# A change to a kernel

A Trainium2 kernel in raw Bass. Each change is traced through the code before it is run; then its result is given, and at the end why.

## The inputs

From the reference program:

~~~python
D_MODEL = 1024
BATCH = 1
SEQ = 512
DEPTH = 1
POOL_WINDOWS = (2, 4, 8, 16)
POOL_GROUPS = len(POOL_WINDOWS)
POOL_WIDTH = D_MODEL // 2
POOL_GW = POOL_WIDTH // POOL_GROUPS
N_HEADS = 16
HEAD_DIM = 64
N_KV_GROUPS = 2
HPG = N_HEADS // N_KV_GROUPS
NSA_WIDTH = N_HEADS * HEAD_DIM
KV_WIDTH = N_KV_GROUPS * HEAD_DIM
CMP_LEN = 32
CMP_STRIDE = 16
CMP_HIDDEN = 256
SEL_BLOCK = 64
N_SEL = 16
WINDOW = 512
Q_BLOCK = 64
SEL_BONUS = 1e4
NEG_INF = -1e30
ROPE_THETA = 10000.0
D_FF = 4 * D_MODEL
RMS_EPS = 1e-6
IN_SIZES = (POOL_WIDTH, NSA_WIDTH, KV_WIDTH, KV_WIDTH, KV_WIDTH, KV_WIDTH, KV_WIDTH, KV_WIDTH, 3 * N_HEADS, 2 * D_MODEL)
N_IN = sum(IN_SIZES)
IN_SPLITS = tuple(int(v) for v in np.cumsum(IN_SIZES)[:-1])
N_FOX_HEADS = 8
N_SB_HEADS = 8
FOX_WIDTH = N_FOX_HEADS * HEAD_DIM
SB_WIDTH = N_SB_HEADS * HEAD_DIM
N_GROUPS = 4
EXPERTS_PER_GROUP = 4
N_EXPERTS = N_GROUPS * EXPERTS_PER_GROUP
TOP_K_EXPERTS = 2
D_FF_EXPERT = D_MODEL // 2
Q_BLOCK_2 = 128
N_MOD = 6
def setup_inputs(seed=0):
    out = dict(first_inputs(seed))
    for name, value in second_inputs(seed + 1).items():
        if name != "x":
            out[name + "_2"] = value
    return out
def setup_inputs(seed=0):
    import zlib
    import numpy as np
    out = dict(_drawn_inputs(seed))
    spreads = {}
    factors = {'pe_k': 8.0,
     'pe_v': 2.815,
     'ada_b_2': 3.143,
     'norm1_g_2': 8.0,
     'b_forget_2': 8.0,
     'norm2_g_2': 4.841,
     'router_group_b_2': 64.0,
     'router_expert_b_2': 8.0,
     'final_g_2': 7.649}
    for name, (base, spread) in spreads.items():
        noise = np.random.default_rng([zlib.crc32(name.encode()), seed]).standard_normal(out[name].shape)
        drawn = base * np.exp(spread * noise) if base else spread * noise
        out[name] = jnp.asarray(drawn.astype(out[name].dtype))
    for name, factor in factors.items():
        out[name] = (out[name] * factor).astype(out[name].dtype)
    return out
~~~

## The kernel

This version passes the check below. Parts that the changes do not touch are left out, as marked.

~~~python
from contextlib import ExitStack
import numpy as np
import concourse.bass as bass
from concourse import mybir
F32 = mybir.dt.float32
F32R = mybir.dt.float32r
BF16 = mybir.dt.bfloat16
I32 = mybir.dt.int32
U32 = mybir.dt.uint32
ALU = mybir.AluOpType
ACT = mybir.ActivationFunctionType
AX = mybir.AxisListType.X
S = 512
D = 1024
# ... lines 15 to 32 left out
    def up(self, *keys):
        self.n += self.step
        for k in keys:
            self.at[k] = self.n
        return self.sem, self.step
# ... lines 38 to 59 left out
        self.ring, self.last = {}, [None] * 8
    def take(self, key, banks):
        self.ring[banks] = self.ring.get(banks, 0) + 1
        i = banks[self.ring[banks] % len(banks)]
        self.bank[key], self.prev[key] = i, self.last[i]
        self.last[i] = key
        return self.aps[i]
# ... lines 67 to 98 left out
    for name, us in (("w2_qa", (0, 1, 2, 3)), ("w2_ka", (0, 1, 2, 3)), ("w2_qb", (0,)),
                     ("w2_va", (0, 1, 2, 3)), ("w2_qb", (1, 2, 3)), ("w2_kb", (0, 1, 2, 3)), ("w2_ga", (0,)),
                     ("w2_vb", (0, 1, 2, 3)), ("w2_ga", (1, 2, 3))):
# ... lines 102 to 108 left out
    for u0, u1 in ((0, 16), (16, NUNIT)):
# ... lines 110 to 122 left out
def build_program(nc, t, ctx):
    def sb(name, shape, dt=F32):
        return ctx.enter_context(nc.sbuf_tensor(name, shape, dt))
    def mark(name, step=1):
        m = Mark(ctx.enter_context(nc.semaphore(name)), step)
        marks.append(m)
        return m
    marks = []
    RS = sb("RS", [128, NSPL, 2, 1024], F32R)
    RH = sb("RH", [128, 2, 8, S], F32R)
# ... lines 133 to 138 left out
    PB = sb("PB", [128, 2, 1280])
    TB = sb("TB", [128, 3, 1280])
# ... lines 141 to 143 left out
    TMP = sb("TMP", [128, 4, S])
    identf = sb("identf", [128, 128])
    rotT = sb("rotT", [128, 128])
    onesf = sb("onesf", [128, 128])
    sltm = sb("sltm", [128, 128])
    identb = sb("identb", [128, 128], BF16)
    maskb = sb("maskb", [128, 128], BF16)
    maskt = sb("maskt", [128, 128], BF16)
    trib = sb("trib", [128, 128], BF16)
    onesb = sb("onesb", [128, 128], BF16)
    vecs = sb("vecs", [128, 64])
    modt = sb("modt", [128, 48])
    gsc = sb("gsc", [128, 32])
    small = sb("small", [128, 64])
    RT = sb("RT", [128, 704])
    PE2 = sb("PE2", [128, 32])
    KCZ = sb("KCZ", [128, 4, 32])
    VBK = sb("VBK", [128, 4, 128])
    stat = sb("stat", [128, 3, 4, 4])
    MB = sb("MB", [128, 80], BF16)
    POS = sb("POS", [128, 8], U32)
    SRC = sb("SRC", [128, 16], U32)
# ... lines 166 to 172 stand in the diff
    A = mark("act_done")
    LOV = mark("dve_weights_lo")
    V = mark("dve_done")
    LOP = mark("pool_weights_lo")
    G = mark("pool_done")
    XL = [mark(f"x_landed{i}", 16) for i in range(4)]
    LD = {n: mark(f"landed_{n}", 16) for n in (
        "vecs", "onesf", "identf", "rotT", "tab", "sltm", "maskb", "maskz", "maskt", "pe2", "mcb", "cw2",
        "ctb", "wp", "ict", "mod", "modt", "adab", "nf", "fb0", "fb1", "fb2", "fb3", "rw", "rk", "io", "src", "none", "g2r", "g2b", "gfb", "shr", "shb")}
    NONE = mark("slot_table_cleared", 16)
    ZERO = mark("last_unit_rows_cleared", 16)
    LAST = [mark(f"all_rows_landed{i}", 16) for i in range(4)]
    AGAIN = mark("out_stored_again", 16)
    SCAT = mark("slot_table_written", 16)
    SLOT = mark("slot_table_landed", 16)
    HST = mark("token_rows_stored", 16)
    XS = [mark(f"unit_rows_landed{i}", 16) for i in range(2)]
    YS = [mark(f"unit_rows_stored{i}", 16) for i in range(2)]
    XE = [mark(f"extra_rows_landed{i}", 16) for i in range(2)]
    YE = [mark(f"extra_rows_stored{i}", 16) for i in range(2)]
    GAT = [mark(f"token_rows_landed{i}", 16) for i in range(4)]
    OUT = mark("out_stored", 16)
    plan, moe0, always = make_plan(t)
    IDX = {(name, u): n for n, (name, u, _) in enumerate(plan)}
# ... lines 197 to 204 left out
    before = [sum(p[0] not in ring_of for p in plan[:n]) for n in range(moe0 + 1)]
    wide = [NWIDE - 1, NWIDE - 2] + list(range(NRAW, NRAW + 7)) + [(before[moe0] + i) % NRAW for i in range(NRAW)]
    wide += [NRAW + 8, NRAW + 9, NRAW + 7, NRAW + 10, NRAW + 11]
    LANDED = [mark(f"raw_landed{i}", 16) for i in range(len(raws))]
    slot, raw_prev, held = {}, {}, {}
    spl, spl_prev, sheld, lo_by = {}, {}, {}, {}
    for n, (name, u, kind) in enumerate(plan):
# ... lines 212 to 255 left out
    def lo_half(eng, n, mark):
        s = spl[n]
        eng.wait_ge(*HI(n))
        if n == GATES:
            r, h = (a.rearrange("p (k c) -> p k c", c=128) for a in (raws[slot[n]], RS[:, s, 0, :]))
            eng.tensor_tensor(h[:, :, 64:112], r[:, :, 0:48], hif(h[:, :, 0:48]), ALU.subtract).then_inc(*mark.up(n))
            return
        eng.tensor_tensor(RS[:, s, 1, :], raws[slot[n]], hif(RS[:, s, 0, :]), ALU.subtract).then_inc(*mark.up(n))
# ... lines 264 to 274 left out
    RST, GTS = RT[:, 0:512], RT[:, 512:704]
# ... lines 276 to 297 left out
    UU, UA, UB, UC = PB[:, 0, 0:512], PB[:, 0, 512:1024], PB[:, 1, 0:512], PB[:, 1, 512:1024]
# ... lines 299 to 310 left out
    RW, RK, IO = flat(VBK[:, :, :])[:, 0:256], flat(KCZ[:, :, :])[:, 0:96], flat(VBK[:, :, :])[:, 256:384]
    SUM4 = RK[:, 64:84]
# ... lines 313 to 317 left out
    PICK = [[TMP[:, j, 128 * i:128 * i + 128] for i in range(4)] for j in (0, 3)]
    XIN1 = flat(VV[:, :, :])
    HROWS = [PB[:, 0, 0:1024], PB[:, 1, 0:1024], TB[:, 0, 0:1024], TB[:, 1, 0:1024]]
    XIN, YOUT = [PB[:, 0, 0:1024], PB[:, 1, 0:1024]], [TB[:, 0, 0:1024], TB[:, 1, 0:1024]]
# ... lines 322 to 328 stand in the diff
          [PB[:, 0, 0:1024], PB[:, 1, 0:1024]], [TB[:, 0, 0:1024], TB[:, 1, 0:1024]]]
    down14 = [raws[slot[IDX["w_down", (14, c)]]] for c in range(4)]
    OB = [down14[0:2], [flat(TMP[:, 0:2, :]), flat(TMP[:, 2:4, :])], down14[2:4], [PB[:, 0, 0:1024], PB[:, 1, 0:1024]]]
# ... lines 332 to 334 left out
    RB = (0, 1, 2, 3, 4, 5, 6)
    RG, at = {}, 0
    for name, w in (("gm", 4), ("gh", 16), ("gm2", 4), ("em", 64), ("es", 16), ("m1", 4), ("o1", 16), ("m1b", 4),
                    ("e2", 16), ("m2", 4), ("o2", 16), ("m2b", 4), ("o12", 16), ("oe0", 64), ("oe1", 64), ("rank", 80), ("xe", 16),
                    ("xa", 16), ("xi", 16), ("base", 16), ("vl", 64), ("pos", 8), ("ej", 8), ("cj", 112), ("mm", 64), ("gx", 16),
                    ("gs", 4), ("ex", 4), ("no0", 4), ("r0", 4), ("no1", 4), ("r1", 4), ("tk", 4), ("s0", 4), ("s1", 4), ("r15", 4), ("w15", 4), ("w15b", 4), ("no2", 4)):
        RG[name] = TMP[:, 1:3, :].rearrange("p a n -> p (a n)")[:, at:at + w]
        at += w
    for name in ("gh", "es", "o1", "e2", "o2", "o12", "gx"):
        RG[name] = RG[name].rearrange("p (i n) -> p i n", n=4)
# ... lines 345 to 357 left out
    def tensor(pe):
        ps.restart()
        def take(key, banks=ALL8):
            b = ps.take(key, banks)
            if ps.prev[key] is not None:
                pe.wait_ge(*freed(ps.prev[key]))
            return b
# ... lines 365 to 388 left out
        def dense_two(units, R, high, ready, banks=ALL8, between=()):
            tiles_ = [IDX[u] for u in units]
            bs = [take(u, banks) for u in units]
            for k in range(8):
                c = 128 * k
                if k in between:
                    between[k]()
                pe.wait_ge(*high(k))
                for n, b in zip(tiles_, bs):
                    wh, wl = RS[:, spl[n], 0, c:c + 128], RS[:, spl[n], 1, c:c + 128]
                    if k == 0:
                        pe.wait_ge(*HI(n))
                    pe.matmul(b[:, :], wh, R[:, 0, k, :], start=(k == 0), stop=False)
                    if k == 0:
                        pe.wait_ge(*lo(n))
                    pe.matmul(b[:, :], wl, R[:, 0, k, :], start=False, stop=False)
                pe.wait_ge(*ready(k))
                for key, n, b in zip(units, tiles_, bs):
                    last = pe.matmul(b[:, :], RS[:, spl[n], 0, c:c + 128], R[:, 1, k, :], start=False, stop=(k == 7))
                    if k == 7:
                        last.then_inc(*P.up(key, ("fed", n)))
# ... lines 410 to 435 left out
        def row_sums(key, acc, banks=ALL8):
            b = take(key, banks)
            for i in range(4):
                last = pe.matmul(b[:, i:i + 1], acc[:, 128 * i:128 * i + 128], onesf[:, 0:1], start=True, stop=True)
            last.then_inc(*P.up(key))
        def spread_sums(key, acc, banks=ALL8):
            pe.matmul(take(key, banks), onesf[:, :], acc, start=True, stop=True).then_inc(*P.up(key))
        def spread(key, ready, col, banks=ALL8):
# ... lines 444 to 466 left out
        def first_sums():
            pe.wait_ge(*LD["onesf"](0))
# ... lines 469 to 473 left out
        def compress_in():
# ... lines 475 to 477 left out
            for c in range(4):
# ... lines 479 to 481 left out
                for q in range(4):
                    lp = 4 * c + q
                    for kv in range(2):
                        last = pe.matmul(b[64 * kv:64 * kv + 62, 0:256], FP[kv][:, lp * 62:lp * 62 + 62],
                                         raws[slot[ns[kv]]][:, q * 256:q * 256 + 256], start=(lp == 0), stop=(lp == 15),
                                         skip_group_check=True)
# ... lines 488 to 559 left out
        def nsa_values(s):
            pr, br = s // 2, s % 2
            if br == 0:
# ... lines 563 to 566 left out
                pe.matmul(b[:, :], VBK[:, 2 * (pr // 4) + pr % 2, :], PC[:, pr // 2, :], start=True, stop=False,
                          skip_group_check=True)
# ... lines 569 to 571 left out
            for j in range(4):
                x, _ = TPX[j]
                for a in range(2):
                    if j < 3:
                        pe.wait_ge(*freed(("ntp", s, a, x)))
                    last = pe.matmul(b[64 * a:64 * a + 64, 128 * j:512],
                                     VV[:, br, 128 * j + 64 * (pr // 4):128 * j + 64 * (pr // 4) + 64],
                                     TB[:, a, PACK[j]:PACK[j] + 512 - 128 * j], start=False, stop=False,
                                     skip_group_check=True)
            last.then_inc(*P.up(("npv", s)))
        def gates():
# ... lines 583 to 586 left out
            for k in range(8):
                pe.matmul(b[0:112, :], RS[:, s, 0, 128 * k:128 * k + 112], RH[:, 0, k, :], start=(k == 0), stop=(k == 7),
                          skip_group_check=True)
                last = pe.matmul(b[0:48, :], RS[:, s, 0, 128 * k:128 * k + 48], RH[:, 1, k, :], start=False, stop=(k == 7),
                                 skip_group_check=True)
# ... lines 592 to 654 left out
        def modulation(J):
            b = take(("ada", J), (7,))
            pe.wait_ge(*V(("ada", 16 * J + 15)))
            for c in range(4):
                last = pe.matmul(b[32 * c:32 * c + 1, :], onesf[:, 0:1],
                                 ACC[2 * J + c // 2][:, 512 * (c % 2):512 * (c % 2) + 512], start=True, stop=True,
                                 skip_group_check=True)
            last.then_inc(*P.up(("ada", J)))
        for f in range(4):
# ... lines 664 to 673 left out
            if f == 3:
                b = take("modt", RB)
                pe.wait_ge(*LD["modt"](0))
                pe.transpose(b[:, 0:48], MT, identf[0:48, 0:48]).then_inc(*P.up("modt"))
            dense_two([("w_ff2", 8 * f), ("w_ff2", 8 * f + 1)], RH,
                      lambda k: A(("fh", 8 * f + k)),
                      lambda k: V(("ft", 8 * f + k)) if k % 2 == 0 else G(("ft", 8 * f + k)), RB)
            for m in range(2, 8):
                dense("w_ff2", 8 * f + m, RH, 0, 8, None, RB)
        def forget(ks):
            for k in ks:
                pe.wait_ge(*V(("ev", ("w_ff2", 24 + k))))
                last = pe.matmul(ps["fa"][32 * (k % 4):32 * (k % 4) + 32, :], FAW[:, 32 * k:32 * k + 32], X[:, k, :],
                                 start=(k < 4), stop=(k >= 4), skip_group_check=True)
            last.then_inc(*P.up("fa"))
        b = take(("rms", 4), RB)
        for j, (ready, acc) in enumerate(((V(("sq4", 6)), SQ2), (A(("sq4a", 7)), TMP[:, 3, :]))):
            pe.wait_ge(*ready)
            for i in range(4):
                last = pe.matmul(b[:, i:i + 1], acc[:, 128 * i:128 * i + 128], onesf[:, 0:1], start=(i == j == 0),
                                 stop=(j == 1), skip_group_check=True)
            if j == 0:
                take("fa", RB)
# ... lines 697 to 714 stand in the diff
            pe.matmul(b[0:8, :], vecs[:, V_BF + 2:V_BF + 10], FAS, start=True, stop=True).then_inc(*P.up(("w2_fa", 0)))
        def pair_scores(n):
            p = n % 4
            pe.wait_ge(*A(("ev", ("w2_qa" if n < 4 else "w2_qb", p))))
            pe.wait_ge(*A(("ev", ("w2_ka" if n < 4 else "w2_kb", p))))
            for both in ((3, 2), (0, 1)):
                for i in both:
                    x, o = NBK[i]
                    for a in range(2):
                        b = ps["pk", n, a, x] if o else take(("pk", n, a, x), RB)
                        h = slice(64 * a, 64 * a + 64)
                        pe.matmul(b[:, o:o + 128 * (i + 1)], QP[h, p, 128 * i:128 * i + 128], KP[n][h, 0:128 * (i + 1)],
                                  start=True, stop=False, skip_group_check=True)
                for i in both:
                    x, o = NBK[i]
                    for a in range(2):
                        last = pe.matmul(ps["pk", n, a, x][:, o + 128 * i:o + 128 * i + 128], identb[:, :],
                                         (maskb if n < 4 else maskt)[:, :], start=False, stop=True,
                                         skip_group_check=True)
# ... lines 734 to 749 left out
        def pair_values(n):
            b = take(("po", n), (7,))
            pe.wait_ge(*V(("ev", ("w2_va" if n < 4 else "w2_vb", 3))))
            for j in range(4):
                x, _ = TPX[j]
                for a in range(2):
# ... lines 756 to 758 left out
                    last = pe.matmul(b[64 * a:64 * a + 64, 128 * j:512], VA[j][:, h:h + 64],
                                     TB[:, a, PACK[j]:PACK[j] + 512 - 128 * j], start=(j == 0), stop=(j == 3),
                                     skip_group_check=True)
            last.then_inc(*P.up(("ppv", n), ("po", n)))
# ... lines 763 to 770 stand in the diff
        projected("w2_ka", 0, 1)
        pair_scores(0)
        projected("w2_ka", 2)
# ... lines 774 to 778 left out
        dense_rows("w2_va", RH, RB)
# ... lines 780 to 822 left out
        pe.matmul(b[:, 0:32], onesf[0:32, :], RD, start=True, stop=True).then_inc(*P.up("bias_rows"))
        dense_two([("w2_out", 0), ("w2_out", 1)], RH, lambda k: A(("mg2", k)), lambda k: V(("mg2", k)) if k % 2 == 0 else G(("mg2", k)), RB)
        for m in range(2, 8):
            dense("w2_out", m, RH, 0, 8, None, RB)
        def token_rows(i, hf, bank):
            b = take(("hr", i, hf), (bank,))
            pe.wait_ge(*A(("xg", 4 * hf + 3)))
            for k in range(4):
                pe.matmul(b[:, 128 * k:128 * k + 128], M[:, 4 * hf + k, 128 * i:128 * i + 128], identf[:, :], start=(k == 0),
                          stop=False, is_transpose=True, skip_group_check=True)
        def shifted_rows(i, hf):
# ... lines 834 to 836 left out
            pe.matmul(ps["hr", i, hf][:, :], ROOTS[:, 128 * i:128 * i + 128], SHIFTS[:, 512 * hf:512 * hf + 512], start=False, stop=True,
                      skip_group_check=True).then_inc(*P.up(("hr", i, hf)))
        b = take("logits", (7,))
        pe.wait_ge(*G("rwg"))
        for k in range(8):
            pe.wait_ge(*V(("ev", ("w2_out", k))))
# ... lines 843 to 850 stand in the diff
        for i in range(4):
            last = pe.matmul(b[:, 20 * i:20 * i + 20], TMP[:, 0, 128 * i:128 * i + 128], SUM4, start=True, stop=True)
        last.then_inc(*P.up("logits_t"))
# ... lines 854 to 867 left out
        for i, bank in enumerate((6, 7)):
# ... lines 869 to 871 left out
        b = take("rank", (4,))
        pe.wait_ge(*V("mb"))
        for i in range(4):
            for ii in range(i + 1):
                pe.matmul(b[:, 16 * i:16 * i + 16], trib[:, :] if ii == i else onesb[:, :],
                          MB[:, 16 * ii:16 * ii + 16], start=(ii == 0 and i == 0), stop=False, skip_group_check=True)
        for ii in range(4):
            last = pe.matmul(b[:, 64:80], onesb[:, :], MB[:, 16 * ii:16 * ii + 16], start=False, stop=(ii == 3),
                             skip_group_check=True)
        last.then_inc(*P.up("rank"))
# ... lines 882 to 892 stand in the diff
                b = take(("xt", 0, hf), (hf,))
                if hf == 0:
                    pe.wait_ge(*V(("pick", 0)))
                else:
                    slot_list("list", 1)
                for i in range(4):
                    if hf == 0 and i == 1:
                        pe.wait_ge(*V(("pick", "rest")))
                    pe.wait_ge(*A(("row", i, hf)))
                    for k in range(4):
                        c = 512 * hf + 128 * k
                        last = pe.matmul(b[:, 128 * k:128 * k + 128], HROWS[i][:, c:c + 128], PICK[0][i],
                                         start=(i == k == 0), stop=(i == 3), skip_group_check=True)
                last.then_inc(*P.up(("xt", 0, hf)))
        def prep(u):
            if u == 0:
                first_rows()
                return
            rows_ = XIN1 if u == 1 else XIN[u % 2]
            for hf in range(2):
                b = take(("xt", u, hf), (hf,))
                if hf == 0:
                    pe.wait_ge(*(XS if u < 16 else XE)[u % 2](u))
                transposes(b, [(b[:, 128 * k:128 * k + 128], rows_[:, 512 * hf + 128 * k:512 * hf + 128 * k + 128])
                               for k in range(4)], ("xt", u, hf))
        def up(u, name, bi):
            d = XH[u % 2]
            b = take((name, u), (bi,))
# ... lines 921 to 927 stand in the diff
                s = spl[n]
                pe.wait_ge(*HI(n))
                for kk in range(2):
                    k = 2 * c + kk
                    if k in (0, 4) and name == "w_gate":
                        pe.wait_ge(*V(("xh", u, k // 4)))
                    xh, xlo = (d[:, x, k // 4, 128 * (k % 4):128 * (k % 4) + 128] for x in (0, 1))
                    wh, wl = (RS[:, s, x, 512 * kk:512 * kk + 512] for x in (0, 1))
                    pe.matmul(b[:, :], xh, wh, start=(k == 0), stop=False)
                    pe.matmul(b[:, :], xlo, wh, start=False, stop=False)
                    if kk == 0:
                        pe.wait_ge(*lo(n))
                    last = pe.matmul(b[:, :], xh, wl, start=False, stop=(k == 7))
                last.then_inc(*P.up(("fed", n), (name, u)))
# ... lines 942 to 1002 left out
        for i in range(4):
            for hf in range(2):
# ... lines 1005 to 1008 left out
                pe.matmul(ps["z", i, hf][:, :], PICKT[:, 128 * i:128 * i + 128], YOUT[1][:, 512 * hf:512 * hf + 512],
                          start=False, stop=True, skip_group_check=True).then_inc(*P.up(("z", i, hf)))
# ... lines 1011 to 1018 left out
    def scalar(act):
        def evict(key, out, func=ACT.Copy, rows=slice(0, 128), cols=slice(0, 512), also=(), **kw):
# ... lines 1021 to 1024 left out
        def spread_root(key):
            act.wait_ge(*P(key))
            act.activation(RST, ps[key], ACT.Sqrt, bias=small[:, 0:1], scale=1.0 / D).then_inc(*A.up(("ev", key)))
        def root(key, col, src=None):
# ... lines 1029 to 1035 left out
        for k in range(8):
            if k % 2 == 0:
                act.wait_ge(*XL[k // 2](0))
            act.activation(RH[:, 0, k, :], X[:, k, :], ACT.Copy, scale=GM_VECS(VG_MIX, k)).then_inc(*A.up(("h", k)))
# ... lines 1040 to 1163 left out
        def merged_hi(k, tag):
            act.wait_ge(*G((tag + "sum", k)))
            act.activation(RH[:, 0, k, :], M[:, k, :], ACT.Copy).then_inc(*A.up((tag, k)))
# ... lines 1167 to 1192 left out
        for f in range(4):
            for m in range(8):
                splits_act(act, IDX["w_ff1", 8 * f + m])
                if f == m == 0:
                    act.wait_ge(*P(("rms", 2)))
                    act.activation(RST, ps["rms", 2], ACT.Identity, bias=small[:, 0:1], scale=1.0 / D).then_inc(
# ... lines 1199 to 1212 left out
                act.activation(RH[:, 0, m, :], TMP[:, 2 + i, :], ACT.Copy).then_inc(*A.up(("fh", 8 * f + m)))
# ... lines 1214 to 1222 left out
            for m in range(8):
                if f < 3 or m < 7:
                    splits_act(act, IDX["w_ff2", 8 * f + m])
                if f == 3 and m == 0:
                    act.wait_ge(*P("modt"))
                    act.dma_start(RW, t["rw"]).then_inc(*LD["rw"].up(0))
                if f == 3:
# ... lines 1230 to 1235 left out
                    else:
# ... lines 1237 to 1239 left out
                        if m >= 3:
                            act.wait_ge(*G(("sq3", m - 2)))
                        square("sq3a", m, TMP[:, m % 2, :])
        act.wait_ge(*P(("rms", 4)))
        act.activation(NR[:, 4:8], ps["rms", 4][:, 0:4], ACT.Sqrt, bias=small[:, 3:4], scale=1.0 / D).then_inc(
            *A.up("n2r", ("ev", ("rms", 4))))
        splits_act(act, IDX["w_ff2", 31])
        for k in range(8):
            act.wait_ge(*V(("h2w", k)))
            act.activation(RH[:, 0, k, :], TMP[:, k % 4, :], ACT.Identity, bias=modt[:, k:k + 1]).then_inc(
# ... lines 1250 to 1287 left out
        act.wait_ge(*V(("h2", 7)))
# ... lines 1289 to 1378 left out
        act.dma_start(RK, t["rk"]).then_inc(*LD["rk"].up(0))
# ... lines 1380 to 1383 left out
        for m in range(8):
# ... lines 1385 to 1395 left out
            else:
                if m >= 3:
                    act.wait_ge(*G(("sq5", m - 2)))
# ... lines 1399 to 1408 left out
        act.wait_ge(*G(("sq5", 6)))
        evict("logits", TMP[:, 0, :])
        root(("rms", 5), 0)
        act.wait_ge(*A(("ev", ("rms", 5))))
# ... lines 1413 to 1415 left out
        act.wait_ge(*V(("rr", ("rms", 5))))
        for hf in range(2):
            for i in range(4):
                evict(("hr", i, hf), HROWS[i][:, 512 * hf:512 * hf + 512], scale=NRQ[:, i:i + 1], also=[("row", i, hf)])
                if hf == 1:
                    act.wait_ge(*A(("row", i, 1)))
                    act.dma_start(t["hs"][128 * i:128 * i + 128, :], HROWS[i]).then_inc(*HST.up("all"))
        hi_half(act, EARLY)
        def rows_hi(u, hf):
            act.wait_ge(*P(("xt", u, hf)))
            act.activation(XH[u % 2][:, 0, hf, :], ps["xt", u, hf], ACT.Copy).then_inc(*A.up(("xh", u, hf)))
# ... lines 1427 to 1488 left out
    def vector(dve):
        def tt(out, a, b, op, *keys):
            dve.tensor_tensor(out, a, b, op).then_inc(*V.up(*keys))
# ... lines 1492 to 1494 left out
        def row_root(key, out=NR[:, 0:4]):
            dve.wait_ge(*A(("ev", key)))
            dve.reciprocal(out, NR[:, 0:4]).then_inc(*V.up(("rr", key)))
        def spread_inverse(key):
            dve.wait_ge(*A(("ev", key)))
            dve.reciprocal(RST, RST).then_inc(*V.up(("rr", key)))
# ... lines 1501 to 1540 left out
        def blocks(u):
# ... lines 1542 to 1547 left out
            src = ps["w_qkv", u]
# ... lines 1549 to 1592 left out
        def compress_out():
# ... lines 1594 to 1596 left out
            for g in range(2):
                for a in range(2):
                    for z in range(2):
                        r0 = 64 * a + 32 * z
# ... lines 1601 to 1671 left out
            dve.tensor_copy(TB[:, a, 512 * x:512 * x + 512], ps[key]).then_inc(*V.up(("ev", key)))
# ... lines 1673 to 1749 left out
        def pooled(u):
# ... lines 1751 to 1756 left out
            src, sh, k = UU, 1, 0
            while sh < w:
                dst = (UA, UB)[k % 2]
                dve.tensor_copy(dst[:, 0:sh], src[:, 0:sh]).then_inc(*V.up(("us", u, sh)))
                tt(dst[:, sh:], src[:, sh:], src[:, 0:512 - sh], ALU.add, ("us", u, sh))
                after(("us", u, sh))
                src, sh, k = dst, sh * 2, k + 1
# ... lines 1764 to 1766 left out
            dve.tensor_scalar(src[:, 16:], src[:, 16:], 1.0 / w, None, ALU.mult).then_inc(*V.up(("um", u)))
# ... lines 1768 to 1810 left out
        def last_square(tag, prev):
            dve.wait_ge(*A((tag + "a", 7)))
            dve.wait_ge(*prev)
            tt(RST, RST, TMP[:, 1, :], ALU.add, (tag, 7))
# ... lines 1815 to 1845 left out
        for f in range(4):
# ... lines 1847 to 1871 left out
            if f == 3:
                dve.wait_ge(*LD["adab"](0))
                dve.wait_ge(*P("modt"))
# ... lines 1875 to 1899 left out
        def h2_lo(k):
            dve.wait_ge(*A(("h2", k)))
            dve.scalar_tensor_tensor(RH[:, 1, k, :], TMP[:, k % 4, :], modt[:, k:k + 1], hif(RH[:, 0, k, :]), ALU.add,
                                     ALU.subtract).then_inc(*V.up(("h2", k)))
# ... lines 1904 to 1917 left out
        dve.wait_ge(*P("shift_logits"))
# ... lines 1919 to 1961 left out
            dve.tensor_copy(TB[:, a, 512 * x:512 * x + 512], ps[key]).then_inc(*V.up(("ev", key)))
# ... lines 1963 to 1973 left out
                dve.tensor_copy(VA[i], ps[name, i]).then_inc(*V.up(("ev", (name, i))))
        tiles_of("w2_qa", range(4))
# ... lines 1976 to 2049 left out
        for m in range(8):
            splits_dve(dve, IDX["w2_out", m])
            dve.wait_ge(*P(("w2_out", m)))
            dve.scalar_tensor_tensor(X[:, m, :], ps["w2_out", m], modt[:, 16 + m:17 + m], X[:, m, :], ALU.mult,
# ... lines 2054 to 2056 left out
                dve.tensor_copy(RBW, ps["bias_rows"][:, 0:20]).then_inc(*V.up("rbw", ("ev", "bias_rows")))
            elif m == 5:
                dve.wait_ge(*LD["g2r"](0))
# ... lines 2060 to 2069 stand in the diff
        after(("rr", ("rms", 5)))
        dve.wait_ge(*P("logits_t"))
        LG4 = LG.rearrange("p (i n) -> p i n", i=4)
# ... lines 2073 to 2083 left out
        def rtt(out, a, b, op, *keys):
            step()
            dve.tensor_tensor(out, a, b, op).then_inc(*chain(*keys))
# ... lines 2087 to 2092 left out
        def rts(out, a, s1, s2, op0, *op1, keys=()):
            step()
            dve.tensor_scalar(out, a, s1, s2, op0, *op1).then_inc(*chain(*keys))
# ... lines 2096 to 2098 left out
        def rcopy(out, a, *keys):
            step()
            dve.tensor_copy(out, a).then_inc(*chain(*keys))
# ... lines 2102 to 2104 left out
        def b3(a, n):
            return a.unsqueeze(2).broadcast_to([128, 4, n])
# ... lines 2107 to 2118 left out
        EXP, JJ = RK[:, 16:32], RK[:, 32:39]
        dve.wait_ge(*LD["rk"](0))
# ... lines 2121 to 2124 left out
        rtt(em4, E4, gh4, ALU.mult)
# ... lines 2126 to 2129 left out
        rtt(RG["o12"], RG["o1"], RG["o2"], ALU.add)
        rtt(MB[:, 0:64].rearrange("p (i g e) -> p i g e", i=4, g=4), gh4, RG["o12"].unsqueeze(2).broadcast_to([128, 4, 4, 4]),
            ALU.mult, "mb")
        rank, xe, xa, xi = RG["rank"], RG["xe"], RG["xa"], RG["xi"]
        for u in range(2):
            rts(RG[f"no{u}"], MB[:, u:64:16], 1e6, -1e6, ALU.mult, ALU.add)
# ... lines 2136 to 2145 stand in the diff
        for oe, o in zip(OE, (RG["o1"], RG["o2"])):
            rtt(oe.rearrange("p (i g e) -> p i g e", i=4, g=4), gh4, o.unsqueeze(2).broadcast_to([128, 4, 4, 4]),
                ALU.mult)
        rcopy(rank, ps["rank"][:, 0:80], ("ev", "rank"))
        rts(xe, rank[:, 64:80], 128.5, None, ALU.is_gt)
        for lim in (256.5, 384.5):
            rstt(xe, rank[:, 64:80], lim, xe, ALU.is_gt, ALU.add)
# ... lines 2153 to 2158 left out
        rtt(base, base, EXP, ALU.subtract)
        R3, V3, M3 = (a.rearrange("p (i e) -> p i e", i=4) for a in (rank[:, 0:64], RG["vl"], mm))
        rts(mm, rank[:, 0:64], 127.5, None, ALU.is_gt)
        rtt(V3, M3, base.unsqueeze(1).broadcast_to([128, 4, 16]), ALU.mult)
# ... lines 2163 to 2169 left out
        rcopy(SLOT1[:, :], ps["list"][:, 0:1], "list", ("ev", "list"))
        for kk in range(2):
            rcopy(RG[f"s{kk}"], OE[kk][:, 15:64:16], "in15")
        POSF = RG["pos"]
        for kk in range(2):
            rtt(OE[kk], OE[kk], RG["vl"], ALU.mult)
            rsum(POSF[:, 4 * kk:4 * kk + 4], OE[kk].rearrange("p (i n) -> p i n", n=16))
        rcopy(POS[:, :], POSF, "pos")
# ... lines 2178 to 2182 left out
        dve.reciprocal(WK[:, 0, :], RG["gs"]).then_inc(*chain("wk0"))
        rtt(WK[:, 1, :], WK[:, 0, :], RG["ex"], ALU.mult, "wk")
        rows_lo(0, 1)
# ... lines 2186 to 2192 stand in the diff
                JJ[0:1, :].unsqueeze(2).broadcast_to([1, 7, 16]), ALU.is_lt)
            rsum(ej[0:1, 0:7], cj[0:1])
            rts(ej[0:1, 0:7], ej[0:1, 0:7], 15.0, None, ALU.min)
# ... lines 2196 to 2203 stand in the diff
        def tiles(name, u, between=None):
            for c in range(4):
                splits_dve(dve, IDX[name, (u, c)])
                if between and c == between[0]:
                    between[1](between[2])
        def finish_rows(u):
            if u == 0:
                dve.wait_ge(*HST("all"))
                dve.wait_ge(*P(("xt", 0, 1)))
# ... lines 2213 to 2311 left out
    def gpsimd(pool):
        def tt(out, a, b, op, *keys):
            pool.tensor_tensor(out, a, b, op).then_inc(*G.up(*keys))
        lo_half(pool, 1, LOP)
        for dst, src, ld in ((identb[:, :], identf[:, :], "identf"), (maskb[:, :], PC[:, 2, 0:128], "maskb"),
# ... lines 2317 to 2319 left out
            pool.tensor_copy(dst, src).then_inc(*G.up("masks"))
# ... lines 2321 to 2415 left out
        tiles_of("w2_qa", range(4))
# ... lines 2417 to 2426 left out
        pool.wait_ge(*P("shift_logits"))
# ... lines 2428 to 2456 left out
        for m in range(8):
            splits_pool(pool, IDX["w2_out", m])
            if m == 6:
                pool.wait_ge(*G(("sq5", 5)))
# ... lines 2461 to 2463 left out
            add_square("sq5", m)
# ... lines 2465 to 2468 left out
        pool.wait_ge(*LD["src"](0))
        pool.wait_ge(*NONE("all"))
        pool.wait_ge(*V("pos"))
        for j in range(8):
            if j == 1:
# ... lines 2474 to 2490 stand in the diff
            pool.wait_ge(*V(("y", u)))
            pool.indirect_dma_start(t["ys"], bass.IndirectOffsetOnAxis(ap=SLOTS[:, u, 1:2], axis=0), YOUT[u % 2], None,
                                    bounds_check=2 * S - 1, oob_is_err=False).then_inc(*(YS if u < 16 else YE)[u % 2].up(u))
        def clear_last():
            pool.wait_ge(*P(("xt", 1, 1)))
            pool.memset(XIN1, 0.0).then_inc(*G.up("zeros"))
            pool.wait_ge(*G("zeros"))
            pool.indirect_dma_start(t["ys"], bass.IndirectOffsetOnAxis(ap=SLOTS[:, 15, 1:2], axis=0), XIN1, None,
                                    bounds_check=2 * S - 1, oob_is_err=False).then_inc(*ZERO.up("all"))
        def shares_of_last():
# ... lines 2501 to 2504 left out
            pool.tensor_scalar(RG["r15"], RG["r15"], 1e6, -1e6, ALU.mult, ALU.add).then_inc(*G.up("n15"))
            pool.wait_ge(*G("n15"))
            tt(RG["r15"], RG["r15"], RG["rank"][:, 15:64:16], ALU.add, "r15")
# ... lines 2508 to 2512 left out
            for i in range(4):
                pool.tensor_scalar(PICK[1][i], IO, RG["r15"][:, i:i + 1], RG["w15"][:, i:i + 1], ALU.is_equal,
                                   ALU.mult).then_inc(*G.up("pick15"))
        def experts(u0, u1):
# ... lines 2517 to 2524 stand in the diff
                    shares_of_last()
                if first + 2 + u - u0 < u1:
                    load_x(first + 2 + u - u0)
# ... lines 2528 to 2534 left out
    def sync(sp):
        def late(n):
# ... lines 2537 to 2540 left out
            return t[name][bass.ds(unit_of[j], 1), c, :, :].rearrange("a p n -> (a p) n")
        def load(n):
# ... lines 2543 to 2549 left out
            elif before is None and r >= NRAW:
                if r < NRAW + 7:
                    sp.wait_ge(*P(("w2_sb", 7)))
                elif r == NRAW + 7:
                    sp.wait_ge(*XS[1](1))
                elif r < NRAW + 10:
                    sp.wait_ge(*P(("hr", 3, 0)))
                elif r < NRAW + 12:
                    sp.wait_ge(*XS[1](1))
# ... lines 2559 to 2566 left out
            if n >= always:
                src = late(n)
            elif n >= moe0:
                src = t[name][u[0], u[1]]
            else:
                src = t[name][u]
            sp.dma_start(raws[r], src).then_inc(*LANDED[r].up(n))
# ... lines 2574 to 2639 left out
        sp.wait_ge(*P(("xt", 15, 1)))
# ... lines 2641 to 2645 left out
        def again():
            for n in range(always, len(plan)):
                loads(plan[n][:2])
            for u in range(NUNIT - 2, NUNIT):
                sp.wait_ge(*XE[u % 2](u))
# ... lines 2651 to 2685 left out
def constants():
# ... lines 2687 to 2701 left out
    c["maskz"] = np.concatenate([np.zeros((128, 384), f), c["maskb"]], axis=1)
    c["maskt"] = np.where(j >= i, NEG, 0.0).astype(f)
    inv = np.power(f(10000.0), -np.arange(0, 64, 2, dtype=f) / f(64)).astype(f)
    def table(pos):
        ang = (pos.astype(f)[:, None] * inv[None, :]).astype(f)
        ang = np.concatenate([ang, ang], axis=-1)
        return np.cos(ang).T.astype(f), np.sin(ang).T.astype(f)
    co, si = table(np.arange(S))
    c["tab"] = np.stack([np.concatenate([co, co]), np.concatenate([si, si])], axis=1)
    co, si = table(np.arange(CMP) * 16 + 31)
    c["ctb"] = np.concatenate([np.tile(co, (2, 2)), np.tile(si, (2, 2))], axis=1)
    tt_ = np.arange(S).reshape(4, 128).T[:, :, None]
    n = np.arange(32)[None, None, :]
    c["mcb"] = np.where((16 * n + 31 > tt_) | (n == 31), NEG, 0.0).astype(f).reshape(128, 128)
    c["ict"] = np.tile(np.concatenate([1.0 / np.minimum(np.arange(16) + 1, w) for w in (2, 4, 8, 16)]).astype(f), (128, 1))
    rk = np.zeros((128, 96), f)
# ... lines 2718 to 2723 stand in the diff
    j, p = np.arange(8)[None, :], np.arange(128)[:, None]
    tok, dst = 128 * (j % 4) + p, 512 * (j // 4) + 128 * (j % 4) + p
    c["src"] = np.stack([tok, dst], axis=2).reshape(128, 16).astype(np.uint32)
    c["none"] = np.broadcast_to((4096 + np.arange(128 * NUNIT)).reshape(128, NUNIT, 1), (128, NUNIT, 2)).astype(np.uint32)
    c["io"] = np.tile(np.arange(128, dtype=f), (128, 1))
    return c
def layout(i):
# ... lines 2731 to 2733 left out
    u, q, kc, vc, ks, vs, kw, vw, g, gm = np.split(w, np.cumsum([512, 1024, 128, 128, 128, 128, 128, 128, 48]), axis=1)
    a["w_qkv"] = tiles(np.concatenate([q, ks, kw, kc, vc, vs, vw, g], axis=1), pad=80)
# ... lines 2736 to 2740 left out
    a["cw2"] = np.concatenate([c2, c2, v2], axis=2)
# ... lines 2742 to 2783 left out
def build(nc, arrays):
# ... lines 2785 to 2788 left out
    t["hs"] = nc.dram_tensor("hs", (S, D), F32, kind="Internal").ap()
# ... lines 2790 to 2802 left out
~~~

## The check

Each version is built for the chip and then run in the instruction-level simulator with its race detector on. The run must end, and the outputs must be finite and agree with the reference within bounds. A version can fail by a data race, a semaphore race, a deadlock, NaN or inf, wrong values, a read of memory that it has not written, or a refusal by the build. The simulator fills memory that was never written with NaN and refuses most reads of bytes that still belong to an earlier tile.

## Change 1, to the kernel above

~~~diff
--- before.py
+++ after.py
@@ -166,7 +166,7 @@
     SLOTS = sb("SLOTS", [128, NUNIT, 2], U32)
     EXI = sb("EXI", [1, 8], I32)
     SLOT1 = sb("SLOT1", [128, 1], U32)
-    SLOT2 = sb("SLOT2", [128, 1], U32)
+    SLOT23 = sb("SLOT23", [128, 2], U32)
     ps = Psum([ctx.enter_context(nc.psum_tensor(f"ps{i}", [128, 512], F32))[:, :] for i in range(8)])
     P = mark("pe_done")
     HI = mark("act_weights_hi")
@@ -322,7 +322,9 @@
     XH = [RH[:, :, 0:2, :], RH[:, :, 2:4, :]]
     AH = [RH[:, :, 4, :], RH[:, :, 5, :]]
     GU = [PC[:, 0, :], PC[:, 1, :]]
-    PICKS = [TMP[:, j, :].rearrange("p (i n) -> p i n", i=4) for j in (0, 3)]
+    PICKS = TMP[:, 0, :].rearrange("p (i n) -> p i n", i=4)
+    PICKL = [TMP[:, 3, 256 * j:256 * j + 256].bitcast(BF16).rearrange("p (i n) -> p i n", i=4) for j in range(2)]
+    TKB = MB[:, 64:72]
     IO4 = IO.unsqueeze(1).broadcast_to([128, 4, 128])
     PICKT = flat(VBK[:, :, :])
     OX = [[flat(PC[:, 0:2, :]), flat(PC[:, 2:4, :])], [flat(TMP[:, 0:2, :]), flat(TMP[:, 2:4, :])],
@@ -697,18 +699,16 @@
                 pe.wait_ge(*V("faw"))
                 forget(range(4))
         last.then_inc(*P.up(("rms", 4)))
+        c = take("shift_logits", (7,))
+        for k in range(8):
+            pe.matmul(c[0:32, 0:1], RW[:, 32 * k:32 * k + 32], modt[:, 24 + k:25 + k], start=(k == 0), stop=(k == 7))
         spread(("rmsb", 4), "n2b", 4, RB)
         forget(range(4, 8))
-        def shifted():
-            b = take("shift_logits", (7,))
-            for k in range(8):
-                pe.matmul(b[0:32, 0:1], RW[:, 32 * k:32 * k + 32], modt[:, 24 + k:25 + k], start=(k == 0), stop=(k == 7))
-            for k in range(8):
-                last = pe.matmul(b[0:8, 1:2], RW[:, 32 * k + 20:32 * k + 28], modt[:, k:k + 1], start=(k == 0), stop=(k == 7))
-            last.then_inc(*P.up("shift_logits"))
-        def final_norm():
-            pe.wait_ge(*V(("sq3", 7)))
-            spread_sums(("rms", 3), RST, RB)
+        pe.wait_ge(*V(("sq3", 7)))
+        spread_sums(("rms", 3), RST, RB)
+        for k in range(8):
+            last = pe.matmul(c[0:8, 1:2], RW[:, 32 * k + 20:32 * k + 28], modt[:, k:k + 1], start=(k == 0), stop=(k == 7))
+        last.then_inc(*P.up("shift_logits"))
         def forget_sum():
             b = take(("w2_fa", 0), RB)
             pe.wait_ge(*V("fas"))
@@ -763,8 +763,7 @@
         def projected(name, *us):
             for u in us:
                 dense(name, u, RH, 0, 8, None, RB)
-        dense_two([("w2_qa", 0), ("w2_qa", 1)], RH, lambda k: A(("h2", k)), lambda k: V(("h2", k)), RB,
-                  {2: shifted, 4: final_norm})
+        dense_two([("w2_qa", 0), ("w2_qa", 1)], RH, lambda k: A(("h2", k)), lambda k: V(("h2", k)), RB)
         projected("w2_qa", 2)
         forget_sum()
         projected("w2_qa", 3)
@@ -843,8 +842,12 @@
             last = pe.matmul(b[32 * (k % 4):32 * (k % 4) + 32, :], RW[:, 32 * k:32 * k + 32], X[:, k, :], start=(k < 4),
                              stop=(k >= 4), skip_group_check=True)
         last.then_inc(*P.up("logits"))
-        pe.wait_ge(*V(("sq5", 7)))
-        row_sums(("rms", 5), RST, (4,))
+        b = take(("rms", 5), (4,))
+        for i in range(4):
+            if i % 2 == 0:
+                pe.wait_ge(*V(("sq5", 7, i // 2)))
+            last = pe.matmul(b[:, i:i + 1], RST[:, 128 * i:128 * i + 128], onesf[:, 0:1], start=True, stop=True)
+        last.then_inc(*P.up(("rms", 5)))
         b = take("logits_t", (5,))
         pe.wait_ge(*LD["rk"](0))
         pe.wait_ge(*A(("ev", "logits")))
@@ -882,11 +885,14 @@
         shifted_rows(2, 1)
         token_rows(3, 1, 1)
         shifted_rows(3, 1)
-        def slot_list(key, u):
+        def slot_list(key, *us):
             b = take(key, (7,))
-            pe.wait_ge(*V(("pick", u)))
-            for i in range(4):
-                last = pe.matmul(b[:, 0:1], PICK[1][i], RG["tk"][:, i:i + 1], start=(i == 0), stop=(i == 3))
+            for c, u in enumerate(us):
+                pe.wait_ge(*V(("pick", u)))
+                for i in range(4):
+                    for x in range(2):
+                        last = pe.matmul(b[:, c:c + 1], PICKL[u % 2][:, i, :], TKB[:, 2 * i + x:2 * i + x + 1],
+                                         start=(c == i == x == 0), stop=(i == 3 and x == 1), skip_group_check=True)
             last.then_inc(*P.up(key))
         def first_rows():
             for hf in range(2):
@@ -921,7 +927,7 @@
             for c in range(4):
                 if u == 0 and name == "w_up":
                     if c == 1:
-                        slot_list("list2", 2)
+                        slot_list("list23", 2, 3)
                     elif c == 2:
                         prep(1)
                 n = IDX[name, (u, c)]
@@ -2060,10 +2066,14 @@
                 dve.wait_ge(*LD["g2b"](0))
                 tt(G2, G2, G2B, ALU.add, "g2")
             elif m == 7:
-                last_square("sq5", G(("sq5", 6)))
+                dve.wait_ge(*A(("sq5a", 7)))
+                dve.wait_ge(*G(("sq5", 6)))
+                for j in range(2):
+                    h = slice(256 * j, 256 * j + 256)
+                    tt(RST[:, h], RST[:, h], TMP[:, 1, h], ALU.add, ("sq5", 7, j))
         after("g2")
-        dve.wait_ge(*LD["src"](0))
-        dve.tensor_copy(RG["tk"], SRC[:, 0:8:2]).then_inc(*V.up("tk"))
+        dve.wait_ge(*LD["rk"](0))
+        dve.tensor_copy(TKB, RK[:, 40:48]).then_inc(*V.up("tk"))
         row_root(("rms", 5), NRQ)
         dve.wait_ge(*A("stack"))
         tt(STACK[:, :, 1, :], NR[:, 0:4].unsqueeze(2).broadcast_to([128, 4, 32]), hif(STACK)[:, :, 0, :], ALU.subtract, "stack")
@@ -2136,10 +2146,10 @@
         dve.wait_ge(*P("rank"))
         rtt(RG["r0"], ps["rank"][:, 0:64:16], RG["no0"], ALU.add)
         dve.wait_ge(*LD["io"](0))
-        rtt(PICKS[0][:, 0:1], IO4[:, 0:1], b3(RG["r0"], 128)[:, 0:1], ALU.is_equal, ("pick", 0))
-        rtt(PICKS[0][:, 1:4], IO4[:, 1:4], b3(RG["r0"], 128)[:, 1:4], ALU.is_equal, ("pick", "rest"))
+        rtt(PICKS[:, 0:1], IO4[:, 0:1], b3(RG["r0"], 128)[:, 0:1], ALU.is_equal, ("pick", 0))
+        rtt(PICKS[:, 1:4], IO4[:, 1:4], b3(RG["r0"], 128)[:, 1:4], ALU.is_equal, ("pick", "rest"))
         rtt(RG["r1"], ps["rank"][:, 1:64:16], RG["no1"], ALU.add)
-        rtt(PICKS[1], IO4, b3(RG["r1"], 128), ALU.is_equal, ("pick", 1))
+        rtt(PICKL[1], IO4, b3(RG["r1"], 128), ALU.is_equal, ("pick", 1))
         rtt(RG["gx"], G3, b3(RG["gm"], 4), ALU.subtract, "gx")
         rtt(RG["ex"], RG["m2"], RG["m1"], ALU.subtract, "ex")
         OE = [RG["oe0"], RG["oe1"]]
@@ -2186,7 +2196,10 @@
         lo_half(dve, EARLY, LOV)
         rts(RG["no1"], MB[:, 2:64:16], 1e6, -1e6, ALU.mult, ALU.add)
         rtt(RG["r1"], rank[:, 2:64:16], RG["no1"], ALU.add)
-        rtt(PICKS[1], IO4, b3(RG["r1"], 128), ALU.is_equal, ("pick", 2))
+        rtt(PICKL[0], IO4, b3(RG["r1"], 128), ALU.is_equal, ("pick", 2))
+        rts(RG["no1"], MB[:, 3:64:16], 1e6, -1e6, ALU.mult, ALU.add)
+        rtt(RG["r1"], rank[:, 3:64:16], RG["no1"], ALU.add)
+        rtt(PICKL[1], IO4, b3(RG["r1"], 128), ALU.is_equal, ("pick", 3))
         def further_units():
             ej, cj = RG["ej"], RG["cj"].rearrange("p (j e) -> p j e", j=7)
             rtt(cj[0:1], xi[0:1, :].unsqueeze(1).broadcast_to([1, 7, 16]),
@@ -2196,8 +2209,8 @@
             rcopy(ej[0:1, 7:8], xi[0:1, 15:16])
             rcopy(EXI[0:1, 0:8], ej[0:1, 0:8], "exi")
         def third_list():
-            dve.wait_ge(*P("list2"))
-            rcopy(SLOT2[:, :], ps["list2"][:, 0:1], "list2", ("ev", "list2"))
+            dve.wait_ge(*P("list23"))
+            rcopy(SLOT23[:, :], ps["list23"][:, 0:2], "list23", ("ev", "list23"))
         def prep(u):
             for hf in range(2):
                 rows_lo(u, hf)
@@ -2474,17 +2487,18 @@
                 pool.wait_ge(*V("list"))
                 pool.wait_ge(*HST("all"))
                 pool.indirect_dma_start(XIN1, None, t["hs"], bass.IndirectOffsetOnAxis(ap=SLOT1[:, 0:1], axis=0)).then_inc(*XS[1].up(1))
-            elif j == 5:
-                pool.wait_ge(*V("list2"))
-                pool.wait_ge(*P(("xt", 0, 1)))
-                pool.indirect_dma_start(XIN[0], None, t["hs"], bass.IndirectOffsetOnAxis(ap=SLOT2[:, 0:1], axis=0)).then_inc(*XS[0].up(2))
             pool.indirect_dma_start(t["tab_slots"], bass.IndirectOffsetOnAxis(ap=POS[:, j:j + 1], axis=0),
                                     SRC[:, 2 * j:2 * j + 2], None).then_inc(*SCAT.up("all"))
+        pool.wait_ge(*V("list23"))
+        pool.wait_ge(*P(("xt", 0, 1)))
+        for u in (2, 3):
+            pool.indirect_dma_start(XIN[u % 2], None, t["hs"], bass.IndirectOffsetOnAxis(ap=SLOT23[:, u - 2:u - 1], axis=0)).then_inc(
+                *XS[u % 2].up(u))
         pool.wait_ge(*SCAT("all"))
         pool.dma_start(flat(SLOTS[:, :, :]), t["tab_slots"].rearrange("(p u) c -> p (u c)", p=128)).then_inc(*SLOT.up("all"))
         pool.wait_ge(*SLOT("all"))
         def load_x(u):
-            pool.wait_ge(*P(("xt", 0 if u == 3 else u - 2, 1)))
+            pool.wait_ge(*P(("xt", u - 2, 1)))
             pool.indirect_dma_start(XIN[u % 2], None, t["hs"], bass.IndirectOffsetOnAxis(ap=SLOTS[:, u, 0:1], axis=0),
                                     bounds_check=S - 1, oob_is_err=False).then_inc(*(XS if u < 16 else XE)[u % 2].up(u))
         def store(u):
@@ -2517,8 +2531,8 @@
             first = max(u0, 2)
             if u0:
                 load_x(first)
-            load_x(first + 1)
-            if u0 == 0:
+                load_x(first + 1)
+            else:
                 clear_last()
             for u in range(u0, u1):
                 if u == 6:
@@ -2718,6 +2732,8 @@
     rk[:, 0:16] = np.tile(np.array([4, 3, 2, 1], f), 4)
     rk[:, 16:32] = np.arange(16)
     rk[:, 32:39] = np.arange(7) + 0.5
+    for i in range(4):
+        rk[:, 40 + 2 * i], rk[:, 41 + 2 * i] = 128 * i, np.arange(128)
     for e in range(20):
         rk[e::32, 64 + e] = 1
     c["rk"] = rk
~~~

### Trace

1. Hunks in order.
 - SLOT2 becomes SLOT23, [128,2] U32.
 - PICKS becomes TMP row 0 only. PICKL is two bf16 views of 512 columns in TMP row 3. TKB is MB[:, 64:72].
 - `shifted` and `final_norm` become straight-line code before `dense_two`. They touch bank 7, one RB bank, RW and modt.
 - `dense_two` loses its hooks.
 - ("rms",5) is written out, with waits on ("sq5",7,0) and ("sq5",7,1).
 - `slot_list` takes several units and uses bf16 operands. "list2" becomes "list23".
 - DVE: the last sq5 add is halved, TKB is copied from RK, the pick for unit 3 is added, and the list copy is two columns.
 - Pool: units 2 and 3 are gathered after the eight scatters, and `load_x`/`experts` are trimmed.
 - Constants: rk columns 40 to 47.

2. PICKL bytes. TMP[:,3,0:256] is 256 fp32, or 512 bf16, split as i=4, n=128. j=1 covers 256:512. Each fits row 3, and the old PICKS[1] covered that whole row. The DVE output is 0 or 1, exact in bf16, and goes to SBUF, so the narrow-write rule of PSUM does not apply. MB already takes bf16 results of `rtt`.

3. TKB. MB is 80 columns; the mask fills 0:64 and the rank matmuls read `MB[:, 16 * ii:16 * ii + 16]`, ii up to 3, so 64:72 meets no printed use. The source RK[:,40:48] lies between JJ (32:39) and SUM4 (64:84). The host writes 128*i at 40+2i and 0..127 at 41+2i: 0, 128, 256, 384 and 0..127 are all exact in bf16. Their sum 128*i+p equals the `tok` of SRC. The DMA's landing is awaited by `dve.wait_ge(*LD["rk"](0))`.
 Could that earlier wait deadlock? The ACT queue issues the RK load ahead of its w2_out loop, and PE awaits the same load before "logits_t". Nothing printed makes that load depend on DVE passing this point.

4. `slot_list("list", 1)`. PE waits V(("pick",1)). The TKB copy is earlier on the same DVE counter, so it has completed. Eight matmuls i=0..3, x=0,1 go to b[:,0:1]; start is true only at c=i=x=0. PICKL[1][:, i, :] is [128 tokens, 128 slots] and TKB one column, both bf16, so operand types match. The result is the token number in fp32 PSUM.

5. "list23", us=(2,3). c=0: eight matmuls from PICKL[0] into column 0, the first with start. c=1: PICKL[1] into column 1 without start. Does column 1 accumulate stale data? The Trainium skill's PSUM page says the first_mm matmul clears the bits of the whole 2 KiB bank over the quadrants written; M=128 gives all four. So column 1's bit is clear, its first matmul overwrites, the rest add. Column 0 is complete and untouched by the clear.

6. PICKL[1] is rewritten for unit 3 after being read for unit 1. DVE runs `rcopy(SLOT1[:, :], ps["list"][:, 0:1], "list", ...)` before the pick 2 and pick 3 lines. The wait on P("list") is in omitted lines, but that copy reads the PE result and needs it in the passing version; with it, the unit 1 reads are done before the rewrite. PICKL[0] is written once.
 Later `PICK[1][i]` is overwritten by Pool in `shares_of_last` at u == 6. By then Pool has passed V("list23"), raised after DVE waited P("list23"). The reads are over.

7. Pick 3 values: MB[:,3:64:16] gives expert 3 in the four token tiles, four columns, matching no1 and r1. rank[:,3:64:16] matches. `rts` and `rtt` go through `step()`/`chain`, so the reuse of no1 and r1 is ordered on DVE as the earlier reuse for unit 2 was.

8. Cycle through the lists. PE in `up(0, "w_up")` at c == 1 takes bank 7, freed by ("ev","list"), then waits picks 2 and 3, both issued by DVE before its expert work. `third_list` then waits P("list23"). Pool waits V("list23") later than before, after all scatters. PE's prep(1) needs XS[1](1), issued at j == 1, ahead of that wait. No cycle appears.

9. Gathers. XIN[0] and XIN[1] are HROWS[0] and [1] (PB). Pool has waited HST("all") at j == 1 and P(("xt",0,1)) here, so the stores and the PE reads are finished. The old path to unit 3 waited on P(("xt",0,1)) too. Does XS keep its order? XS[1]: unit 1 gives 16, unit 3 gives 32, unit 5 follows from `load_x(5)`; XS[0]: unit 2 first, then 4. In `experts(0,16)`, first=2, so u=0 calls load_x(4), waiting ("xt",2,1); u=1 calls load_x(5). The last trip under 16 is load_x(15) at u=11. In the second call, load_x(16) and load_x(17) remain inside `if u0:`. load_x(3) is no longer called, so dropping its special case is harmless. Two increments on one XS semaphore in flight? Unit 3's gather waits on list23 and ("xt",0,1), but not directly on unit 1. Is unit 1's landed? SLOT23 comes from PE's list23 at c == 1, before prep(1), so unit 1's gather may still be flying when unit 3's is issued on the same semaphore.

10. Follow that. XS[1](1) is reached at 16. The DMA page warns that two DMAs in flight on one semaphore can meet a wait with the later one's early increments. The old load_x(3) came after SLOT("all"), whose wait also does not wait for XS[1]; its wait was P(("xt",0,1)), not ("xt",1,1). So does anything order unit 1's landing before unit 3's issue? V("list23") follows P("list23"), raised before PE's prep(1) awaits XS[1](1). Other waiters: SP's `sp.wait_ge(*XS[1](1))` for raw loads. Those raw tiles could feed PE's units before list23, but the printed lines do not show it: slots NRAW+7 and NRAW+10, +11 are loaded after it, and which plan tiles use them is not printed. Previously the same shape existed: load_x(3) after SLOT("all"), with no printed wait on XS[1] either. SLOT follows SCAT("all") and the table load, none of which implies that the unit 1 gather finished.

11. So the new code issues unit 3 earlier, but the printed ordering facts between unit 1's gather and unit 3's were the same in the passing version: Pool queue order, P(("xt",0,1)), V(list2) at j == 5. New waits are a superset except SLOT, and SCAT/SLOT carry no ordering on XS[1]. That makes the semaphore hazard a residual possibility, dependent on the detector's treatment of increments from one queue, not a change in its relations.

12. Shift logits. The take of bank 7 meets only the last ("ada",J) as previous user, evicted before "modt". RW's landing is not awaited in the printed lines; V("faw") was awaited earlier in the same sequence, and whether it covers RW is in omitted lines. modt is written by DVE after P("modt"), in the f == 3 block; forget(range(4)) awaits V(("ev",("w2_ff2",27))), which should stand later on the counter. The second group's start clears bits, not column 0's data, and P("shift_logits") is raised after both.

13. V(("sq3",7)) now precedes `dense_two`. `last_square` reads TMP[:,1,:], which h2w(1) overwrites, so DVE does it before then; its inputs need no PE work beyond ff2 and nothing of w2_qa. The RB ring shifts: rms 3, qa 0, qa 1. Their previous keys, seven takes back, are w_ff2 tiles, whose evictions forget(4..7) awaited.

14. sq5 halves: columns 0:256 serve i=0,1 and 256:512 serve i=2,3, with the waits at i=0 and i=2. The two waits of `last_square` are kept. The remaining starts and column outputs equal `row_sums`.

15. Weighing: lists, banks and values close. The riskiest new access is the gather of unit 3 into XIN[1]; its bytes are protected by `pool.wait_ge(*P(("xt", 0, 1)))`, and its semaphore sharing with unit 1 is the chief doubt, next to RW's early read. The forecast is a pass.

Verdict before the run: it passes the check (chance of passing: 74 in 100).

### Result

The version failed with a semaphore race.

~~~text
SemaphoreRace: Pool (I-17959) increments semaphore 155:unit_rows_landed1 from 16 to 32 and is not ordered after SP (I-570)'s wait for it >= 16, which can be met by Pool (I-17930) (incremented it to 16) and also by this update: on hardware the wait may pass after either.
~~~

## Trying a fix

Steps 9 and 10 found it: Pool I-17930 is unit 1's gather, I-17959 unit 3's, and SP I-570 an `XS[1](1)` wait. Step 11 wrongly dismissed it. Pool must itself await `XS[1](1)` first, which also covers PE's wait in `prep(1)`.

~~~diff
--- before.py
+++ after.py
@@ -2491,4 +2491,5 @@
                                     SRC[:, 2 * j:2 * j + 2], None).then_inc(*SCAT.up("all"))
         pool.wait_ge(*V("list23"))
+        pool.wait_ge(*XS[1](1))
         pool.wait_ge(*P(("xt", 0, 1)))
         for u in (2, 3):
~~~

Unit 3's increments become ordered after unit 1's sixteen, which are all that any wait for 16 counts, so every such waiter on SP or PE is safe. No deadlock arises: unit 1's gather is issued at `j == 1`, earlier in Pool's own order. Later units on `XS[1]` still follow `P(("xt", u - 2, 1))`. What remains is a second fault past the stop, perhaps in left-out uses of TMP row 3 or PB; that weighs little. Chance of passing: 88 in 100.

The patched version passed the check.

The pass confirms that awaiting `XS[1](1)` removes the race; the patched version was not run on a chip. It cures the fault but adds more order than needed: standing before the loop, the wait also holds unit 2's gather, on `XS[0]`, until unit 1's has landed. "Pool must itself await" is too strong: unit 3's gather after `SCAT("all")` would likely do.

## Why change 1 failed

An increment is safe when ordered after the wait, or after the increments that the wait counted; unit 3's was ordered after neither. Before the change, `load_x(3)` followed `SCAT("all")`, likely the protection: by the Trainium skill's DMA page all 16 SWDGE engines post, each after its earlier writes, and scatters 1 to 7 follow unit 1's gather.

A chip is exposed too: that page reports stale data when two DMAs in flight share a semaphore. PE's own wait for unit 1 has the same hole. Seven scatters between the gathers may make it rarer (not run).

The trace in hindsight. Step 9 reached the hazard, and step 10 cited the right warning and then went wrong: "SLOT follows SCAT("all") and the table load, none of which implies that the unit 1 gather finished." It assumed that a wait on another semaphore says nothing about `XS[1]`. The j loop issues unit 1's gather before scatter 1, so by the strongly ordered increments the full SCAT count does imply it.

Step 11 built on this: "SCAT/SLOT carry no ordering on XS[1]" and the claim of unchanged relations are both false: the first by those same increments, the second because the diff moves unit 3's gather ahead of exactly that wait. Its "New waits are a superset except SLOT" is false too, since the wait on `SCAT("all")` is also gone from unit 3's path. Step 10's appeal to the passing version having "the same shape" falls with them.

Step 15's other doubt, RW's early read, is in lines that the patched version keeps, so the check found no fault there.

To carry over. When a DMA moves ahead of a wait, even one on another semaphore, check whether that wait also proved an earlier DMA on a shared semaphore complete. If it did, and some wait counts the earlier DMA's increments without the moved one's, the moved DMA needs its own semaphore, or some other order after the earlier DMA's increments or after every wait that they are meant to meet.
